# A change to a kernel

A Trainium2 kernel in Tile. Each change is traced through the code before it is run; then its result is given, and at the end why.

## The inputs

From the reference program:

~~~python
D_MODEL = 1024
BATCH = 1
SEQ = 256
DEPTH = 1
HEAD_DIM = 64
FOX_HEADS = D_MODEL // 2 // HEAD_DIM
RWKV_HEADS = D_MODEL // 2 // HEAD_DIM
FOX_WIDTH = FOX_HEADS * HEAD_DIM
RWKV_WIDTH = RWKV_HEADS * HEAD_DIM
D_MIX = FOX_WIDTH + RWKV_WIDTH
Q_BLOCK = 128
RMS_EPS = 1e-6
LNX_EPS = 64e-5
DECAY_LORA = max(32, int(round(1.8 * D_MODEL ** 0.5 / 32)) * 32)
ICLR_LORA = max(32, int(round(1.8 * D_MODEL ** 0.5 / 32)) * 32)
GATE_LORA = max(32, int(round(0.6 * D_MODEL ** 0.8 / 32)) * 32)
FOX_SPLITS = [FOX_WIDTH, FOX_WIDTH, FOX_WIDTH, FOX_WIDTH, FOX_HEADS, FOX_HEADS, FOX_HEADS]
RWKV_SPLITS = [RWKV_WIDTH, RWKV_WIDTH, RWKV_WIDTH, DECAY_LORA, ICLR_LORA, GATE_LORA]
FOX_COLS = sum(FOX_SPLITS)
RWKV_COLS = sum(RWKV_SPLITS)
D_IN_PROJ = FOX_COLS + RWKV_COLS
FORGET_BIAS_MEAN = 3.0
N_EXPERTS = 64
N_GROUPS = 8
TOPK_GROUPS = 4
TOP_K = 6
D_EXPERT = 256
D_SHARED = 256
ROUTED_SCALE = 2.5
EXPERT_BLOCK = 256
GROUP_HEADS = 4
N_GROUPS_2 = 4
N_IN = sum(IN_SIZES)
def setup_inputs(seed=0):
    out = dict(first_inputs(seed))
    for name, value in second_inputs(seed + 1).items():
        if name != "x":
            out[name + "_2"] = value
    return out
def setup_inputs(seed=0):
    import zlib
    import numpy as np
    out = dict(_drawn_inputs(seed))
    spreads = {}
    factors = {'fox_qn_g': 3.002,
     'fox_kn_g': 3.23,
     'rw_decay_up': 12.095,
     'mlstm_norm_2': 3.22,
     'hgrn_norm_2': 3.206,
     'ffn_conv_b_2': 8.0,
     'fox_on_g': 3.223,
     'rw_lnx_g': 3.026,
     'rw_lnx_b': 5.112}
    for name, (base, spread) in spreads.items():
        noise = np.random.default_rng([zlib.crc32(name.encode()), seed]).standard_normal(out[name].shape)
        drawn = base * np.exp(spread * noise) if base else spread * noise
        out[name] = jnp.asarray(drawn.astype(out[name].dtype))
    for name, factor in factors.items():
        out[name] = (out[name] * factor).astype(out[name].dtype)
    return out
~~~

## The kernel

This version passes the check below. Parts that the changes do not touch are left out, as marked.

~~~python
import math
from contextlib import ExitStack
import numpy as np
import concourse.bass as bass
import concourse.tile as tile
from concourse import mybir
F32 = mybir.dt.float32
F32R = mybir.dt.float32r
BF = mybir.dt.bfloat16
I32 = mybir.dt.int32
AF = mybir.ActivationFunctionType
OP = mybir.AluOpType
AX = mybir.AxisListType
PSUM = bass.MemoryType.PSUM
T = 256
D = 1024
NK = D // 128
C = 64
EPS = 1e-6
LNX_EPS = 64e-5
EXPM05 = float(np.exp(np.float64(-0.5)))
NEG = -1e30
# ... lines 23 to 30 stand in the diff
NF2 = 22
MAGIC = float(0x5F1FFFF9)
STEPS = ((0.703952253, 0.703952253 * 2.38924456), (0.5, 1.5))
class Pack:
    def __init__(self):
        self.at = {}
# ... lines 37 to 41 left out
        self.at[name] = (self.n, cols.shape[1])
# ... lines 43 to 58 left out
IN2 = [("mq", 0), ("mk", 256), ("mv", 512), ("mo", 768), ("cb", 1032), ("cc", 1288), ("ch", 1544), ("aq", 1800),
       ("ak", 2056), ("av", 2312), ("hq", 2568), ("hf", 2824), ("hi", 3080), ("hg", 3336)]
UNITS2 = ["hf", "hq", "hi", "hg", "mq", "mk", "mv", "mo", "aq", "ak", "av", "cb", "cc", "ch"]
# ... lines 62 to 68 left out
def const_pack():
    p = Pack()
    i = np.arange(128)
    p.add("ident", np.eye(128))
# ... lines 73 to 118 left out
    for n, at in IN2:
# ... lines 120 to 133 left out
def layout(x):
    x = {k: np.asarray(v) for k, v in x.items()}
    o = {}
    cp, pp = const_pack(), param_pack(x)
# ... lines 138 to 151 left out
    lora = np.zeros((128, 2, 3, 256), np.float32)
    at = lambda w: np.asarray(w).reshape(-1, 2, 256)
# ... lines 154 to 160 left out
    at = dict(IN2)
# ... lines 162 to 187 left out
    return o, cp.at, pp.at
class Prog:
    def __init__(self, tc, ctx, a, out, cat, pat, dbg=None):
        self.tc, self.nc, self.ctx, self.a, self.out = tc, tc.nc, ctx, a, out
        self.cat, self.pat, self.dbg = cat, pat, dbg
        self.n = 0
    def pool(self, name, bufs=1, space=None, ctx=None, side=None):
        kw = {"space": space} if space is not None else {}
        if side:
            kw["side"] = side
        kw["reuse_waits"] = "tile"
        return (ctx or self.ctx).enter_context(self.tc.tile_pool(name=name, bufs=bufs, **kw))
    def cst(self, name, i=0, n=None):
        o, w = self.cat[name]
        return self.consts[:, o + i:o + (w if n is None else i + n)]
    def par(self, name, i=0, n=1):
        o, w = self.pat[name]
        return self.params[:, o + i:o + i + n]
    def weights(self, src, n=2048):
        if self.pending:
            return self.pending.pop(0)
        ring = self.rings[self.turn % len(self.rings)]
# ... lines 210 to 213 left out
    def ahead(self, *srcs):
        w = [self.weights(src, src.shape[-1]) for src in srcs]
        self.pending = w
    def more(self, name, n, ctx=None):
        r = self.pool(name, bufs=n, ctx=ctx, side="right")
# ... lines 219 to 221 left out
        self.rings, self.turn = self.rings[:-n], 0
    def split(self, h, l, x, eng=None):
        self.nc.scalar.copy(h, x)
        self.tt(l, x, h.bitcast(F32), OP.subtract, eng)
    def show(self, name, ap):
        if self.dbg and name in self.dbg:
# ... lines 228 to 234 stand in the diff
    def ts(self, o, x, s1, s2, op0, op1=OP.bypass, eng=None):
        (eng or self.nc.vector).tensor_scalar(out=o, in0=x, scalar1=s1, scalar2=s2, op0=op0, op1=op1)
    def stt(self, o, x, s, y, op0, op1):
        self.nc.vector.scalar_tensor_tensor(out=o, in0=x, scalar=s, in1=y, op0=op0, op1=op1)
    def act(self, o, x, f, bias=None, scale=1.0, accum=None):
        kw = {} if accum is None else {"accum_out": accum}
        if bias is None:
            bias = 0.0
        self.nc.scalar.activation(o, x, f, bias=bias, scale=scale, **kw)
    def rsqrt(self, x):
# ... lines 245 to 247 left out
        self.ts(y.bitcast(I32), x.bitcast(I32), -0.5, MAGIC, OP.mult, OP.add)
        for i, (u, v) in enumerate(STEPS):
            self.ts(h[:, i], x, -u, None, OP.mult)
        for i, (u, v) in enumerate(STEPS):
            if n <= 2:
                for j in range(n):
                    c = slice(j, j + 1)
                    self.stt(t[:, c], y[:, c], h[:, i, c], y[:, c], OP.mult, OP.mult)
# ... lines 256 to 258 left out
            self.stt(y, t, v, y, OP.add, OP.mult)
        return y
    def gemm(self, w, nchunks, hT, evac, nk=NK, width=256):
        wv = w[:, :nk * width].rearrange("p (k n) -> p k n", k=nk)
        h = hT if callable(hT) else lambda k: hT[:, k, :]
        for c in range(0, nchunks, 2):
            m = min(2, nchunks - c)
            ps = self.ps("mm")
# ... lines 267 to 276 left out
            ps = self.ps("mm")
# ... lines 278 to 281 left out
    def mm3(self, ps, wv, x, nk):
        for k in range(nk):
            if k % 4 == 0:
                m = wv.shape[2]
                wh = self.sp.tile([128, 4, 128], F32R, tag="wh", name="wh")[:, :, :m]
                wl = self.sp.tile([128, 4, 128], F32R, tag="wl", name="wl")[:, :, :m]
                self.split(wh, wl, wv[:, k:k + 4], self.nc.gpsimd if self.alt else None)
                if self.alt is not None:
                    self.alt = not self.alt
            xh, xl = x(k)
            self.mm(ps, wh[:, k % 4, :], xh, start=k == 0, stop=False)
            self.mm(ps, wh[:, k % 4, :], xl, start=False, stop=False)
            self.mm(ps, wl[:, k % 4, :], xh, start=False, stop=k == nk - 1)
    def setup(self):
        nc, a = self.nc, self.a
        cp = self.pool("const")
        self.params = cp.tile([128, a["params"].shape[1]], F32, name="params")
        nc.scalar.dma_start(self.params, a["params"])
        self.consts = cp.tile([128, a["consts"].shape[1]], F32, name="consts")
        nc.scalar.dma_start(self.consts, a["consts"])
        self.ident = self.cst("ident")
# ... lines 303 to 309 stand in the diff
        self.idb = cp.tile([128, 128], BF, name="idb")
        nc.vector.tensor_copy(self.idb, self.ident)
        self.cmb = cp.tile([128, 128], BF, name="cmb")
        nc.vector.tensor_copy(self.cmb, self.cst("cmask"))
        self.cmbT = cp.tile([128, 128], BF, name="cmbT")
        self.tt(self.cmbT, self.cst("before"), self.ident, OP.add)
        self.ts(self.cmbT, self.cmbT, -NEG, NEG, OP.mult, OP.add)
    def ada(self, j):
        ps = self.ps("mm")
# ... lines 319 to 323 left out
        row = self.wk.tile([128, 512], F32, tag="sq", name="row", bufs=self.nsq)
        self.nc.scalar.copy(row, ps)
        pt = self.ps("mm")
        for q in range(4):
            self.nc.tensor.transpose(pt[:, 128 * q:128 * (q + 1)], row[:, 128 * q:128 * (q + 1)], self.ident)
        self.tt(self.mod[:, 16 * j:16 * (j + 1)].rearrange("p (i q) -> p i q", i=4),
                pt.rearrange("p (q i r) -> p i q r", q=4, i=4)[:, :, :, 0],
# ... lines 331 to 340 stand in the diff
        for b in range(2):
            self.mm(ps[:, b:b + 1], s[:, 0, 128 * b:128 * b + 128], self.ones[:, 0:1])
        x = self.wk.tile([128, 8], F32, tag="nx", name="nx", bufs=3)[:, :2]
        self.ts(x, ps[:, 0:2], 1.0 / D, EPS, OP.mult, OP.add)
        y = self.rsqrt(x)
        dg = self.wk.tile([128, 2, 128], F32, tag="dg", name="dg", bufs=1)
        for b in range(2):
            self.ts(dg[:, b], self.ident, y[:, b:b + 1], None, OP.mult)
            self.mm(ps[:, T + 128 * b:T + 128 * b + 128], self.ones, dg[:, b])
        return ps[:, T:]
    def head_rsqrt(self, sq, f):
        ps = self.ps()
        for b in range(2):
            for c in range(2):
                o = 4 * b + 2 * c
                self.mm(ps[:, o:o + 2], sq[:, c, 128 * b:128 * b + 128], self.cst("blk2"))
        x = self.wk.tile([128, 8], F32, tag="nx", name="nx", bufs=3)
        f(x, ps[:, 0:8])
        y = self.rsqrt(x)
        for b in range(2):
            self.nc.tensor.transpose(ps[0:4, T + 128 * b:T + 128 * b + 128], y[:, 4 * b:4 * b + 4], self.ident)
        yT = self.wk.tile([4, T], F32, tag="nT", name="nT")
        self.nc.scalar.copy(yT, ps[0:4, T:])
        pr = self.ps()
        for c in range(2):
            self.mm(pr[:, T * c:T * c + T], self.cst("sel4", 128 * c, 128)[0:4], yT)
        return pr.rearrange("p (k t) -> p k t", k=2)
    def head_rstd(self, x, F, eps):
        sq = F("sq")
        self.act(sq, x, AF.Square)
        return self.head_rsqrt(sq, lambda o, ps: self.ts(o, ps, 1.0 / 64, eps, OP.mult, OP.add))
    def phase_a(self):
# ... lines 373 to 380 stand in the diff
            big = self.pool("rwkvA", bufs=1, ctx=first)
# ... lines 382 to 403 stand in the diff
            mu = self.params[:, o:o + 15]
            self.ts(omu, mu, -1.0, 1.0, OP.mult, OP.add)
            def shifted(dst, i, p=128):
                def f(ps):
                    self.act(dst, ps[:p], AF.Identity, scale=omu[:p, i:i + 1])
                    self.stt(dst[:, 1:], ps[:p, :T - 1], mu[:p, i:i + 1], dst[:, 1:], OP.mult, OP.add)
# ... lines 410 to 417 stand in the diff
                    return ev[c](ps)
                shifted(g1, 14, 32)(ps)
                self.act(faa[32:64], ps[32:64], AF.Identity, bias=self.par("fb")[32:64])
# ... lines 421 to 437 stand in the diff
            self.ts(self.oka, self.par("k_a", 0, 4), -1.0, 1.0, OP.mult, OP.add)
            self.qg = fb.tile([128, 4], F32, name="qg")
            self.ts(self.qg, self.par("qn", 0, 4), 0.125, None, OP.mult)
            self.act(wa[0:64], wa[0:64], AF.Tanh)
# ... lines 442 to 454 stand in the diff
            nc.scalar.dma_start(self.xT, self.a["xT"].rearrange("p (k t) -> p k t", k=NK))
            self.ck = late.tile([128, 4, T], F32, name="ck")
            self.cv = late.tile([128, 2, 512], F32, name="cv")
            self.memory(fb)
            self.more("ringX", RINGX)
# ... lines 460 to 463 left out
            if self.dbg and "catT" in self.dbg:
                for i in range(4):
                    nc.sync.dma_start(self.dbg["catT"][:, 2 * i:2 * i + 2, :], cat[i])
            yh = fb.tile([128, NK, T], F32R, tag="xh", name="yh")
            yl = fb.tile([128, NK, T], F32R, tag="xl", name="yl")
            for i in range(4):
                self.split(yh[:, 2 * i:2 * i + 2, :], yl[:, 2 * i:2 * i + 2, :], cat[i])
            for u in range(4):
                w = self.weights(self.a["w_out"][u])
                def ev2(c, ps, u=u):
                    d = 2 * u + c
                    self.stt(self.xT[:, d, :], ps, self.mod[:, 16 + d:17 + d], self.xT[:, d, :], OP.mult, OP.add)
                self.gemm3(w, 2, lambda k: (yh[:, k, :], yl[:, k, :]), ev2)
            self.show("x1T", self.xT)
    def rwkv(self, big, fb, wa, g0, g1, r, k, v, hf):
        nc = self.nc
        fl = lambda t: t.rearrange("p k t -> p (k t)")
        F = lambda nm: big.tile([128, 2, T], F32, tag="F", bufs=NF, name=nm)
        E = lambda nm, sh: big.tile([128] + sh, F32, tag="E", bufs=NE, name=nm)
# ... lines 483 to 502 stand in the diff
                                     initial=0.0, op0=OP.mult, op1=OP.add)
        self.act(Ep, G, AF.Exp, scale=-EXPM05)
        self.act(Em, G, AF.Exp, scale=EXPM05)
        sq, kk = F("sq"), F("kk")
        for c in range(2):
            self.act(sq[:, c, :], k[:, c, :], AF.Square, scale=par("k_k", c))
        rn = self.head_rsqrt(sq, lambda o, ps: self.ts(o, ps, 1e-24, None, OP.max))
        for c in range(2):
            self.stt(kk[:, c, :], k[:, c, :], par("k_k", c), rn[:, c, :], OP.mult, OP.mult)
        kp = F("kp")
        for c in range(2):
            self.ts(kp[:, c, :], av[:, c, :], par("k_a", c), self.oka[:, c0 + c:c0 + c + 1], OP.mult, OP.add)
        self.tt(kp, kp, k, OP.mult)
        bv = F("bv")
        for c in range(2):
            self.stt(bv[:, c, :], r[:, c, :], par("r_k", c), kp[:, c, :], OP.mult, OP.mult)
        ps = self.ps()
        self.mm(ps, self.cst("blk64"), bv)
        self.tt(fl(bv), ps, fl(v), OP.mult)
        AR, BK = E("AR", [8, 2, C]), E("BK", [8, 2, C])
        EC = big.tile([128, 8], F32, tag="EC", name="EC", bufs=2)
        nc.vector.tensor_copy(EC, B4(Ep)[:, :, C - 1])
        self.stt(AR[:, :, 0, 1:], B4(kk)[:, :, 1:], -1.0, B4(Ep)[:, :, :C - 1], OP.mult, OP.mult)
        self.ts(AR[:, :, 0, 0:1], B4(kk)[:, :, 0:1], -1.0, None, OP.mult)
        self.tt(AR[:, :, 1, :], B4(r), B4(Ep), OP.mult)
        self.tt(kk, kk, av, OP.mult)
# ... lines 529 to 531 left out
        ECb = EC[:, :, None].to_broadcast([128, 8, C])
# ... lines 533 to 535 left out
        for nm, src in (("v", v), ("b", Bp), ("k", Kp)):
            dst = big.tile([128, 2, 256], F32, tag="F", bufs=NF, name="tok" + nm)
            ps = self.ps()
            for b in range(2):
                for c in range(2):
                    o = 256 * b + 128 * c
                    nc.tensor.transpose(ps[:, o:o + 128], src[:, c, 128 * b:128 * b + 128], self.ident)
            nc.scalar.copy(fl(dst), ps)
            tok[nm] = dst
        LT = [E("LT0", [2, 2, 4, C]), E("LT1", [2, 2, 4, C])]
        stm = self.cst("stmask")
        for h in range(4):
            fp = slice(64 * (h % 2), 64 * (h % 2) + 64)
            ps = self.ps()
            for cp in range(2):
                for half in range(2):
                    b = (h // 2) * 4 + 2 * cp + half
                    tp = slice(64 * half, 64 * half + 64)
                    for x in range(2):
                        self.mm(ps[tp, cp * 256 + x * 128:cp * 256 + x * 128 + 128], BK[fp, b, x, :],
                                AR[fp, b].rearrange("p x s -> p (x s)"))
            self.tt(LT[h // 2][:, h % 2].rearrange("p c (x y) s -> p (c x) (y s)", x=2),
                    ps.rearrange("p (a b) -> p a b", a=4), stm[:, None, :].to_broadcast([128, 4, 128]), OP.mult)
        lt = lambda tp, h, cp, x: LT[h // 2][tp, h % 2, cp, x, :]
        LD = big.tile([128, 8, 16], F32, tag="LD", name="LD", bufs=2)
        L4 = F("L4").rearrange("p k t -> p (k t)").rearrange("p (a b s) -> p a b s", a=8, b=4)
        for i in range(2):
            self.tt(L4[:, 4 * i:4 * i + 4], LT[i][:, :, :, 0, :].rearrange("p h c (b s) -> p (h c) b s", b=4),
                    self.cst("blk16")[:, None, :, None].to_broadcast([128, 4, 4, 16]), OP.mult)
        self.tt(L4[:, :, 0:2, :], L4[:, :, 0:2, :], L4[:, :, 2:4, :], OP.add)
        self.tt(LD, L4[:, :, 0, :], L4[:, :, 1, :], OP.add)
        MC = big.tile([128, 8, 16], F32, tag="MC", name="MC", bufs=2)
        nc.vector.tensor_copy(MC, self.cst("id16")[:, None, :].to_broadcast([128, 8, 16]))
        for j in range(15, 0, -1):
            n = 16 - j
            row = self.wk.tile([128, 8, 16], F32, tag="row", name="rowj")
            rw = row[:, :, :n]
# ... lines 573 to 624 stand in the diff
            cp, half = c // 2, c % 2
            tp = slice(64 * half, 64 * half + 64)
            S0, S1 = Sb[c % 2], Sb[(c + 1) % 2]
            rhs = big.tile([128, 4, C], F32, tag="rhs", name="rhs", bufs=2)
            U = big.tile([128, 4, C], F32, tag="U", name="U", bufs=2)
            ps, pu, py = self.ps(), self.ps(), self.ps()
            for pr in range(2):
                if c:
                    self.mm(ps[tp, 128 * pr:128 * pr + 128], AR[:, pr * 4 + c, 0, :], fl(S0[:, pr]), start=pr == 0,
                            stop=False)
            for h in range(4):
                self.mm(ps[tp, 64 * h:64 * h + 64], lt(tp, h, cp, 2), tok["v"][tp, cp, 64 * h:64 * h + 64],
# ... lines 637 to 643 stand in the diff
                    self.mm(py[:, 64 * pr:64 * pr + 64], fl(S0[:, pr]), AR[:, pr * 4 + c, 1, :], start=pr == 0,
                            stop=False)
            for h in range(4):
                fp = slice(64 * (h % 2), 64 * (h % 2) + 64)
                o = py[fp, 64 * (h // 2):64 * (h // 2) + 64]
                self.mm(o, tok["v"][tp, cp, 64 * h:64 * h + 64], lt(tp, h, cp, 3), start=not c and h < 2, stop=False)
                self.mm(o, U[tp, h, :], lt(tp, h, cp, 1), start=False)
            nc.scalar.copy(yT[:, :, C * c:C * c + C], py[:, :128].rearrange("p (k s) -> p k s", k=2))
            if c < 3:
                pn = self.ps()
                for h in range(4):
                    fp = slice(64 * (h % 2), 64 * (h % 2) + 64)
                    o = pn[fp, 64 * (h // 2):64 * (h // 2) + 64]
                    hs = slice(64 * h, 64 * h + 64)
                    self.mm(o, tok["k"][tp, cp, hs], tok["v"][tp, cp, hs], start=h < 2, stop=False)
                    self.mm(o, tok["b"][tp, cp, hs], U[tp, h, :], start=False)
                pv = pn[:, :128].rearrange("p (k s) -> p k s", k=2)
                for hh in range(2):
                    fp = slice(64 * hh, 64 * hh + 64)
                    if c:
                        SE = big.tile([128, 2, C], F32, tag="SE", name="SE", bufs=2)
                        self.tt(SE[fp], S0[fp, :, hh, :],
                                EC[fp].rearrange("p (k c) -> p k c", c=4)[:, :, c:c + 1].to_broadcast([64, 2, C]),
                                OP.mult)
# ... lines 668 to 673 stand in the diff
        rst = self.head_rstd(yT, F, LNX_EPS)
# ... lines 675 to 683 stand in the diff
        fr = slice(32, 64)
        self.act(e[fr], faa[fr], AF.Abs)
        self.act(e[fr], e[fr], AF.Exp, scale=-1.0)
        self.act(e[fr], e[fr], AF.Ln, bias=self.cst("one")[fr])
        self.stt(e[fr], faa[fr], 0.0, e[fr], OP.min, OP.subtract)
        self.cum = fb.tile([128, T], F32, name="fcum")
        one = self.wk.tile([128, T], F32, tag="hk", name="f1", bufs=3)
        nc.vector.memset(one[fr], 1.0)
        nc.vector.tensor_tensor_scan(out=self.cum[fr], data0=one[fr], data1=e[fr], initial=0.0, op0=OP.mult,
                                     op1=OP.subtract)
        self.act(faa[64:128], faa[64:128], AF.Sigmoid)
    def fox(self, fb, faa, x, hf):
        nc = self.nc
        fl = lambda t: t.rearrange("p k t -> p (k t)")
        F = lambda nm: fb.tile([128, 2, T], F32, tag="G", bufs=NG, name=nm)
        k, q, v, g = (F("f" + n) for n in "kqvg")
        for u, t in enumerate((k, q, v, g)):
            w = self.weights(self.a["w_in"][6 + 4 * hf + u])
            self.gemm3(w, 2, x, lambda c, ps: self.act(t[:, c, :], ps, AF.Sigmoid if t is g else AF.Copy))
        cum = self.cum
        for t, r0 in ((k, 64), (v, 96)):
            df = F("fdf")
            self.tt(df[:, :, 1:], t[:, :, :T - 1], t[:, :, 1:], OP.subtract)
            self.ts(df[:, :, 0:1], t[:, :, 0:1], -1.0, None, OP.mult)
            ps = self.ps()
            for c in range(2):
                for hh in range(2):
                    h = r0 + 4 * hf + 2 * c + hh
                    self.mm(ps[64 * hh:64 * hh + 64, T * c:T * c + T],
                            self.ident[r0:r0 + 8, h:h + 1].to_broadcast([8, 64]), faa[r0:r0 + 8])
            self.tt(fl(df), ps, fl(df), OP.mult)
            self.tt(t, t, df, OP.add)
        for t, gn in ((q, self.qg), (k, self.par("kn", 0, 4))):
            rs = self.head_rstd(t, F, EPS)
            for c in range(2):
                d = 2 * hf + c
                self.stt(t[:, c, :], t[:, c, :], gn[:, d:d + 1], rs[:, c, :], OP.mult, OP.mult)
        ps = self.ps()
        for b in range(2):
            for c in range(2):
                o = 256 * b + 128 * c
                nc.tensor.transpose(ps[:, o:o + 128], v[:, c, 128 * b:128 * b + 128], self.ident)
        vt = F("tokf")
        nc.scalar.copy(fl(vt), ps)
        oT = F("foT")
        for c in range(2):
            hp = 2 * hf + c
            po = self.ps()
            for hh in range(2):
                h = 2 * hp + hh
                fp = slice(64 * hh, 64 * hh + 64)
                def bias(ps, n):
                    sel = self.ident[32:40, 32 + h:33 + h].to_broadcast([8, 128])
                    self.mm(ps[:, :n], sel, cum[32:40, :n], start=False, stop=False)
                ptile = self.attend(q[fp, c, :], k[fp, c, :], bias)
                self.pv(po[fp, :T], ptile, vt, 2 * c + hh)
            nc.scalar.copy(oT[:, c, :], po[:, :T])
# ... lines 741 to 749 stand in the diff
        st = self.wk.tile([128, 4], F32, tag="st", name="st", bufs=6)
        nc.vector.tensor_reduce(out=st[:, 0:1], in_=src, axis=AX.X, op=OP.max, negate=True)
        P = self.wk.tile([128, T], F32, tag="P", name="P", bufs=4)[:, :n]
        self.act(P, ps, AF.Exp, bias=st[:, 0:1], accum=st[:, 1:2])
        nc.vector.reciprocal(out=st[:, 2:3], in_=st[:, 1:2])
        self.ts(P, P, st[:, 2:3], None, OP.mult)
        return P
    def attend(self, qT, kT, bias, rel=None):
        nc = self.nc
        pt = self.ps()
        for qb in range(2):
            n = 128 * (qb + 1)
            ps = self.ps()
            self.mm(ps[:, :n], qT[:, 128 * qb:128 * qb + 128], kT[:, :n], stop=rel is not None)
            if rel is None:
                bias(ps, n)
                self.mm(ps[:, n - 128:n], self.idb, self.cmb, start=False)
                P = self.softmax(ps[:, :n], ps[:, :n])
            else:
                s = self.wk.tile([128, T], F32, tag="S", name="S", bufs=2)
                self.tt(s[:, :n], ps[:, :n], rel[:, T - n:], OP.add)
                P = self.softmax(s[:, :n], s[:, :n])
            for kb in range(qb + 1):
                o = 256 if kb else 128 * qb
                nc.tensor.transpose(pt[:, o:o + 128], P[:, 128 * kb:128 * kb + 128], self.ident)
        PT = self.wk.tile([128, 384], F32, tag="PT", name="PT", bufs=3)
        nc.vector.tensor_copy(PT, pt[:, :384])
        return PT
    def pv(self, o, PT, vt, h):
        hs = slice(64 * h, 64 * h + 64)
        self.mm(o, vt[:, 0, hs], PT[:, 0:256], stop=False)
        self.mm(o[:, 128:256], vt[:, 1, hs], PT[:, 256:384], start=False)
    def phase_b(self):
        nc = self.nc
        ctx = ExitStack()
        with ctx:
            self.psum, self.banks = self.pool("psumB", space=PSUM, ctx=ctx), {"mm": 2, "ps": 2}
            self.pacc = self.pool("pacc", space=PSUM, bufs=1, ctx=ctx)
            self.wk, self.nsq = self.pool("wkB", bufs=2, ctx=ctx), 2
            bb = self.pool("bigB", bufs=1, ctx=ctx)
            ip = self.cst("iota")
            rw = bb.tile([128, NK, 64], F32, name="rw")
            nc.scalar.dma_start(rw, self.a["router"].rearrange("p (k e) -> p k e", k=NK))
            rs = bb.tile([128, T], F32, name="rs2")
            nc.scalar.copy(rs, self.rms(self.xT))
            gs = bb.tile([128, 8], F32, name="gs2")
            self.stt(gs, self.mod[:, 32:40], 1.0, self.par("n2g", 0, 8), OP.add, OP.mult)
            def normed():
                h2 = self.wk.tile([128, NK, T], F32, tag="xg", name="h2")
                for k in range(NK):
                    self.stt(h2[:, k, :], self.xT[:, k, :], gs[:, k:k + 1], rs, OP.mult, OP.mult)
                    self.act(h2[:, k, :], h2[:, k, :], AF.Identity, bias=self.mod[:, 24 + k:25 + k])
# ... lines 802 to 805 left out
            for b in range(2):
                for q in range(2):
                    ps = self.ps()
                    for i in range(4):
                        nc.tensor.transpose(ps[:, 128 * i:128 * i + 128], h2[:, 4 * q + i, 128 * b:128 * b + 128],
                                            self.ident)
                    o = slice(512 * q, 512 * q + 512)
                    nc.scalar.copy(hh[:, b, o], ps)
                    self.tt(hl[:, b, o], ps, hh[:, b, o].bitcast(F32), OP.subtract)
            R = self.route(bb, h2, rw)
            acc = [self.pacc.tile([128, 2, T], F32, tag=f"acc{i}", name=f"acc{i}") for i in range(4)]
            sT = self.wk.tile([128, 2, T], F32, tag="sq", name="sT", bufs=self.nsq)
            sg = self.wk.tile([128, 2, T], F32, tag="sq", name="sgs", bufs=self.nsq)
# ... lines 819 to 834 left out
    def route(self, bb, h2, rw):
        nc = self.nc
        iota = self.cst("iota")
        ps = self.ps()
        for k in range(NK):
            self.mm(ps[:64, :T], rw[:, k, :], h2[:, k, :], start=k == 0, stop=k == NK - 1)
        sc = self.wk.tile([128, 2, T], F32, tag="sq", name="sc", bufs=self.nsq)[:64]
        self.act(sc[:, 0], ps[:64, :T], AF.Sigmoid)
        self.ts(sc[:, 1], sc[:, 0], self.par("rb")[:64], None, OP.add)
        W = {n: bb.tile([128, 2, 64], F32, name="r" + n) for n in ("sc", "sel", "m", "w", "p", "c0", "c1", "lw", "t")}
        mb = bb.tile([128, 2, 64], BF, name="rmb")
        bef = bb.tile([128, 2, 128], BF, name="rbef")
        nc.vector.tensor_copy(bef[:, 0], self.cst("before"))
        nc.vector.memset(bef[:, 1], 1.0)
        pt = self.ps()
# ... lines 850 to 856 left out
        for b in range(2):
# ... lines 858 to 861 left out
            gs = bb.tile([128, 3, 8], F32, tag="gsc", name="gsc", bufs=2)
# ... lines 863 to 868 left out
            oh = self.wk.tile([128, 64, 6], F32, tag="sq", name="oh", bufs=self.nsq)
# ... lines 870 to 893 left out
        ps = self.ps()
# ... lines 895 to 902 left out
        gt = self.wk.tile([128, 64, 7], F32, tag="sq", name="gt7", bufs=self.nsq)
# ... lines 904 to 910 left out
        of, nf = (t.rearrange("p i g -> p (i g)") for t in (o, nt))
        E = bb.tile([128, 3, 64], F32, name="rE")
# ... lines 913 to 922 left out
        for b in range(2):
            p, m, c0, c1, lw, t = (W[n][:, b] for n in ("p", "m", "c0", "c1", "lw", "t"))
# ... lines 925 to 942 left out
        W.update(E=E, eidx=eidx, left=left)
# ... lines 944 to 948 left out
    def experts(self, g, R, hh, hl, acc, bb):
# ... lines 950 to 954 left out
        for b in range(2):
            c0, c1 = e4(R["c0"][:, b]), e4(R["c1"][:, b])
# ... lines 957 to 965 left out
        ps = self.ps()
# ... lines 967 to 998 left out
        pg = [self.ps("mm"), self.ps("mm")]
# ... lines 1000 to 1017 left out
        for n in range(2):
            py = [self.ps("mm"), self.ps("mm")]
# ... lines 1020 to 1035 left out
    def leftovers(self, R, normed, acc, bb):
# ... lines 1037 to 1040 left out
        with tc.For_i(0, n, 1) as g:
            h2 = normed()
            for i in range(4):
# ... lines 1044 to 1046 left out
                lb = self.ps("mm")
# ... lines 1048 to 1055 left out
                sT = self.wk.tile([128, 2, T], F32, tag="sq", name="xsT", bufs=self.nsq)
                for f in range(2):
                    pg, pu = self.ps(), self.ps()
# ... lines 1059 to 1078 left out
    def memory(self, fb):
        nc = self.nc
        mT = self.weights(self.a["memT"]).rearrange("p (k t) -> p k t", k=NK)
        rs = self.rms(mT)
        mh = fb.tile([128, NK, T], F32R, tag="xh", name="mh")
        ml = fb.tile([128, NK, T], F32R, tag="xl", name="ml")
        for k in range(NK):
            t = self.wk.tile([128, T], F32, tag="hk", name="hk", bufs=3)
            self.stt(t, mT[:, k, :], self.par("memn", k), rs, OP.mult, OP.mult)
            self.split(mh[:, k, :], ml[:, k, :], t)
        for u in range(2):
            self.gemm3(self.weights(self.a["ck"][u]), 2, lambda k: (mh[:, k, :], ml[:, k, :]),
                       lambda c, ps: nc.scalar.copy(self.ck[:, 2 * u + c, :], ps))
        acc = [self.ps("mm"), self.ps("mm")]
        for k in range(NK):
            if k % 4 == 0:
                wv = self.weights(self.a["cv"][:, 512 * k:512 * k + 2048]).rearrange("p (k n) -> p k n", k=4)
            wh = self.sp.tile([128, 512], F32R, tag="wh", name="vh")
            wl = self.sp.tile([128, 512], F32R, tag="wl", name="vl")
            self.split(wh, wl, wv[:, k % 4, :])
            for b in range(2):
                o = slice(128 * b, 128 * b + 128)
# ... lines 1101 to 1103 left out
        for b in range(2):
            nc.scalar.copy(self.cv[:, b, :], acc[b])
    def scaled(self, gain, pool):
        xh = pool.tile([128, NK, T], F32R, tag="xh", name="xh")
        xl = pool.tile([128, NK, T], F32R, tag="xl", name="xl")
        for k in range(NK):
            g = gain[:, k:k + 1]
            self.act(xh[:, k, :], self.xT[:, k, :], AF.Identity, scale=g)
            self.stt(xl[:, k, :], self.xT[:, k, :], g, xh[:, k, :].bitcast(F32), OP.mult, OP.subtract)
        return lambda k: (xh[:, k, :], xl[:, k, :])
    def prenorm(self, gain, pool):
        x = self.scaled(self.par(gain, 0, 8), pool)
        rs = pool.tile([128, T], F32, tag="rs", name="rs")
        self.nc.vector.tensor_copy(rs, self.rms(self.xT))
        return x, rs
    def postadd(self, h, gain):
        rs = self.rms(h)
        for k in range(NK):
            self.stt(h[:, k, :], h[:, k, :], self.par(gain, k), rs, OP.mult, OP.mult)
            self.tt(self.xT[:, k, :], self.xT[:, k, :], h[:, k, :], OP.add, self.nc.gpsimd if k % 2 else None)
    def phase_c(self):
        nc = self.nc
        fl = lambda t: t.rearrange("p k t -> p (k t)")
        ctx = ExitStack()
        with ctx:
            self.psum, self.banks = self.pool("psumC", space=PSUM, ctx=ctx), {"mm": 3, "ps": 5}
            self.wk, self.nsq = self.pool("wkC", bufs=2, ctx=ctx), 3
            self.sp = self.pool("spC", bufs=3, ctx=ctx)
            mix = ExitStack()
            with mix:
                cc = self.pool("bigC", bufs=1, ctx=mix)
                self.mixer(cc)
            cc = self.pool("bigD", bufs=1, ctx=ctx)
            self.cross(cc)
            self.show("x4T", self.xT)
        ctx = ExitStack()
        with ctx:
            self.psum, self.banks = self.pool("psumF", space=PSUM, ctx=ctx), {"mm": 4}
            self.pacc = self.pool("paccF", space=PSUM, bufs=1, ctx=ctx)
            self.wk, self.nsq = self.pool("wkF", bufs=2, ctx=ctx), 3
            self.sp = self.pool("spF", bufs=4, ctx=ctx)
            self.ffn(self.pool("bigF", bufs=1, ctx=ctx))
            if self.out is not None:
                nc.sync.dma_start(self.out, fl(self.xT))
    def mixer(self, cc):
        nc = self.nc
        fl = lambda t: t.rearrange("p k t -> p (k t)")
        F = lambda nm: cc.tile([128, 2, T], F32, tag="F", bufs=6, name=nm)
# ... lines 1152 to 1159 left out
        self.tt(rel[:, :, 128:], wv[:, :, 128:], self.cst("cmask")[:, None, :].to_broadcast([128, 4, 128]), OP.add,
                nc.gpsimd)
        xn = self.scaled(self.fgm, cc)
        rs = cc.tile([128, T], F32, name="rs12")
        nc.vector.tensor_copy(rs, self.rms(self.xT))
        for k in range(NK):
            self.stt(self.xT[:, k, :], self.xT[:, k, :], self.par("fg", k), rs, OP.mult, OP.mult)
        self.show("x2T", self.xT)
        self.tt(rs, self.rms(self.xT), rs, OP.mult)
        X = {}
        def ev(n):
            t, b = X[n], "b_" + n
            def f(c, ps):
                o, bias = t[:, c, :], self.par(b, c)
                self.tt(o, ps, rs, OP.mult)
                if n in ("mk", "aq"):
                    self.ts(o, o, bias, 0.125, OP.add, OP.mult)
                elif n in ("hf", "mo"):
                    self.act(o, o, AF.Sigmoid, bias=bias)
                elif n in ("hq", "hg"):
                    sg = self.wk.tile([128, T], F32, tag="hk", name="sg", bufs=3)
                    self.act(sg, o, AF.Sigmoid, bias=bias)
# ... lines 1182 to 1192 left out
        Y = [y8[:, 2 * i:2 * i + 2, :] for i in range(4)]
        units(*UNITS2[:4])
        self.hgrn(cc, F, X, Y[3])
        ps = self.ps("mm")
# ... lines 1197 to 1217 left out
        yh = cc.tile([128, NK, T], F32R, tag="xh", name="yh")
        yl = cc.tile([128, NK, T], F32R, tag="xl", name="yl")
# ... lines 1220 to 1227 left out
        ps = self.ps()
# ... lines 1229 to 1235 left out
    def hgrn(self, cc, F, X, Y):
# ... lines 1237 to 1253 left out
        keep = cc.tile([128, 4, 128], F32, name="keep2")
        nc.gpsimd.memset(keep, 1.0)
        nc.gpsimd.memset(keep[:, :, 0:1], 0.0)
        fl = lambda t: t.rearrange("p k t -> p (k t)")
# ... lines 1258 to 1262 left out
        W = [cc.tile([128, 4, 128], F32, name=f"hW{b}") for b in range(3)]
# ... lines 1264 to 1325 left out
    def headnorm(self, Y, F, gain, gate):
        rs = self.head_rstd(Y, F, EPS)
# ... lines 1328 to 1337 left out
        self.act(lf, lf, AF.Ln, bias=self.cst("one")[0:4])
# ... lines 1339 to 1396 left out
    def cross(self, cc):
        nc = self.nc
        xn, rs = self.prenorm("crpre", cc)
# ... lines 1400 to 1404 left out
        for h in range(4):
            pt = self.ps()
# ... lines 1407 to 1429 left out
    def ffn(self, cc):
        nc = self.nc
        xn, rs = self.prenorm("ffpre", cc)
# ... lines 1433 to 1449 left out
            ps = self.ps("mm")
# ... lines 1451 to 1471 left out
def body(tc, a, out, cat, pat, dbg=None, upto=99):
# ... lines 1473 to 1480 left out
def kernel(**inputs):
    import concourse.bacc as _bacc
    from concourse.bass_utils import run_bass_kernel_spmd as _run
    arrays, cat, pat = layout(inputs)
# ... lines 1485 to 1493 left out
~~~

## The check

Each version is built for the chip and then run in the instruction-level simulator with its race detector on. The run must end, and the outputs must be finite and agree with the reference within bounds. A version can fail by a data race, a semaphore race, a deadlock, NaN or inf, wrong values, a read of memory that it has not written, or a refusal by the build. The simulator fills memory that was never written with NaN and refuses most reads of bytes that still belong to an earlier tile. Tile gives a tile its slot at its first write; tiles of one tag take their slots in the order in which the code first writes them, while other ready work may be reordered; a deadlock over slots is found when the kernel is built.

## Change 1, to the kernel above

~~~diff
--- before.py
+++ after.py
@@ -23,8 +23,8 @@
 RING = 4
 RINGX = 4
 RINGY = 4
-NF = 17
-NE = 9
+NF = 16
+NE = 8
 NG = 9
 LEVELS = (64, 32, 16, 8, 4)
 F_MIN = 1.5e-8
@@ -228,7 +228,8 @@
             self.nc.sync.dma_start(self.dbg[name], ap)
     def mm(self, o, l, r, start=True, stop=True):
         self.nc.tensor.matmul(o, l, r, start=start, stop=stop, skip_group_check=True)
-    def ps(self, tag="ps"):
+    def ps(self, tag=None):
+        tag = tag or self.tag
         return self.psum.tile([128, 512], F32, tag=tag, name=tag, bufs=self.banks[tag])
     def tt(self, o, x, y, op, eng=None):
         (eng or self.nc.vector).tensor_tensor(out=o, in0=x, in1=y, op=op)
@@ -303,7 +304,7 @@
         self.ones = self.cst("ones")
         self.cp = cp
         self.rings, self.turn, self.alt = [self.pool("ring", bufs=RING)] * RING, 0, None
-        self.pending = []
+        self.pending, self.tag = [], "ps"
         self.mod = cp.tile([128, 48], F32, name="mod")
         self.fgm = cp.tile([128, 8], F32, name="fgm")
         self.tt(self.fgm, self.par("fg", 0, 8), self.par("mixpre", 0, 8), OP.mult)
@@ -331,10 +332,11 @@
                 self.par("ada_b", 16 * j, 16).rearrange("p (i q) -> p i q", i=4), OP.add)
     def rms(self, xT):
         s = self.wk.tile([128, 2, T], F32, tag="sq", name="sq0", bufs=self.nsq)
-        self.act(s, xT[:, 0:2, :], AF.Square)
+        x = xT if callable(xT) else lambda k: xT[:, k:k + 2, :]
+        self.act(s, x(0), AF.Square)
         for k in range(2, NK, 2):
             sq = self.wk.tile([128, 2, T], F32, tag="sq", name="sq", bufs=self.nsq)
-            self.act(sq, xT[:, k:k + 2, :], AF.Square)
+            self.act(sq, x(k), AF.Square)
             self.tt(s, s, sq, OP.add)
         self.tt(s[:, 0], s[:, 0], s[:, 1], OP.add)
         ps = self.ps("mm")
@@ -373,8 +375,8 @@
         nc = self.nc
         ctx = ExitStack()
         with ctx:
-            self.psum, self.banks = self.pool("psumA", space=PSUM, ctx=ctx), {"mm": 2, "ps": 6}
-            self.wk, self.nsq = self.pool("wkA", bufs=2, ctx=ctx), 3
+            self.psum, self.banks = self.pool("psumA", space=PSUM, ctx=ctx), {"mm": 2, "ps": 4, "fx": 2}
+            self.wk, self.nsq = self.pool("wkA", bufs=2, ctx=ctx), 2
             self.sp = self.pool("spA", bufs=3, ctx=ctx)
             fb = self.pool("foxA", bufs=1, ctx=ctx)
             first = ExitStack()
@@ -382,22 +384,25 @@
             cc = fb.tile([128, 8], F32, name="cc")
             self.act(cc, self.par("c", 0, 8), AF.Sigmoid)
             self.tt(cc, cc, self.par("c", 0, 8), OP.mult)
-            x0 = fb.tile([128, NK, T], F32, tag="cat", name="x0")
-            nc.scalar.dma_start(x0, self.a["xT"].rearrange("p (k t) -> p k t", k=NK))
+            x0 = [big.tile([128, 2, T], F32, tag="F", bufs=NF, name=f"x0{i}") for i in range(4)]
+            for i in range(4):
+                nc.scalar.dma_start(x0[i], self.a["xT"][:, 2 * T * i:2 * T * (i + 1)].rearrange("p (k t) -> p k t", k=2))
             self.cz = fb.tile([128, 8, 32], F32, name="cz")
             nc.vector.memset(self.cz, 0.0)
             nc.vector.tensor_copy(self.cz[:, :, 0], cc)
+            rs = self.rms(lambda k: x0[k // 2])
+            for i in range(4):
+                for k in range(2):
+                    self.stt(x0[i][:, k, :], x0[i][:, k, :], self.par("n1g", 2 * i + k), rs, OP.mult, OP.mult)
             self.ada(0)
             xh = fb.tile([128, NK, T], F32R, tag="xh", name="xh")
             xl = fb.tile([128, NK, T], F32R, tag="xl", name="xl")
-            rs = self.rms(x0)
             gs = fb.tile([128, 8], F32, name="gs1")
-            self.stt(gs, self.mod[:, 8:16], 1.0, self.par("n1g", 0, 8), OP.add, OP.mult)
+            self.ts(gs, self.mod[:, 8:16], 1.0, None, OP.add)
             for k in range(NK):
-                t = self.wk.tile([128, T], F32, tag="hk", name="hk", bufs=3)
-                self.stt(t, x0[:, k, :], gs[:, k:k + 1], rs, OP.mult, OP.mult)
-                self.act(xh[:, k, :], t, AF.Identity, bias=self.mod[:, k:k + 1])
-                self.stt(xl[:, k, :], t, self.mod[:, k:k + 1], xh[:, k, :].bitcast(F32), OP.add, OP.subtract)
+                t = x0[k // 2][:, k % 2, :]
+                self.ts(t, t, gs[:, k:k + 1], self.mod[:, k:k + 1], OP.mult, OP.add)
+                self.split(xh[:, k, :], xl[:, k, :], t)
             x = lambda k: (xh[:, k, :], xl[:, k, :])
             omu = fb.tile([128, 15], F32, name="omu")
             o = self.pat["mu_rkv"][0]
@@ -410,8 +415,8 @@
                 return f
             wa = big.tile([128, T], F32, name="wa")
             g0 = big.tile([128, T], F32, name="g0")
-            g1 = big.tile([32, T], F32, name="g1")
             faa = fb.tile([128, T], F32, name="faa")
+            g1 = faa[:32]
             ev = [shifted(wa, 12), shifted(g0, 13), None]
             def misc(c, ps):
                 if c < 2:
@@ -421,17 +426,16 @@
                 self.act(faa[64:128], ps[64:128], AF.Identity)
             self.gemm3(self.weights(self.a["w_misc0"]), 2, x, misc)
             self.gemm3(self.weights(self.a["w_misc1"], 1024), 1, x, lambda c, ps: misc(2, ps), width=128)
-            R = lambda nm: big.tile([128, 2, T], F32, tag="F", bufs=NF, name=nm)
             def krv(hf):
                 out = []
                 for u, i in enumerate((4, 0, 8)):
-                    t = R("krv"[u] + str(hf))
+                    t = big.tile([128, 2, T], F32, tag="K", bufs=6, name="krv"[u] + str(hf))
                     self.gemm3(self.weights(self.a["w_in"][3 * hf + u]), 2, x,
                                lambda c, ps: shifted(t[:, c, :], i + 2 * hf + c)(ps))
                     out.append(t)
                 return out
-            k0, r0, v0 = krv(0)
-            self.keep = big.tile([128, 8, C], F32, tag="keep", name="keep")
+            krvs = [krv(0), krv(1)]
+            self.keep = big.tile([128, 8, C], BF, tag="keep", name="keep")
             nc.gpsimd.memset(self.keep, 1.0)
             nc.gpsimd.memset(self.keep[:, :, 0:1], 0.0)
             self.oka = big.tile([128, 4], F32, name="oka")
@@ -442,13 +446,13 @@
             self.act(g0, g0, AF.Sigmoid)
             self.act(g1, g1, AF.Sigmoid)
             cat = [None] * 4
-            self.mixed = fb.tile([128, NK, T], F32, tag="cat", name="cat")
-            cat[2] = self.rwkv(big, fb, wa, g0, g1, r0, k0, v0, 0)
-            k1, r1, v1 = krv(1)
-            cat[3] = self.rwkv(big, fb, wa, g0, g1, r1, k1, v1, 1)
+            for hf, (k, r, v) in enumerate(krvs):
+                cat[2 + hf] = self.rwkv(big, fb, wa, g0, g1, r, k, v, hf)
             self.foxgate(fb, faa)
+            self.tag = "fx"
             for hf in range(2):
                 cat[hf] = self.fox(fb, faa, x, hf)
+            self.tag = "ps"
             first.close()
             late = self.pool("late", side="right")
             self.xT = late.tile([128, NK, T], F32, name="xT")
@@ -483,20 +487,17 @@
         B4 = lambda t: t.rearrange("p k (c s) -> p (k c) s", s=C)
         c0 = 2 * hf
         par = lambda nm, c: self.par(nm, c0 + c)
-        sgw, av, gt = F("sgw"), F("av"), F("gt")
-        lora = big.tile([128, 768], F32, tag="E", bufs=NE, name="lora")
-        nc.scalar.dma_start(lora, self.a["lora"][:, 768 * hf:768 * hf + 768])
-        pw, pa, pg = self.ps(), self.ps(), self.ps()
+        sgw, av = F("sgw"), F("av")
+        lora = big.tile([128, 256], F32, tag="lora", name="lora")
+        nc.scalar.dma_start(lora, self.a["lora"][:, 768 * hf:768 * hf + 256])
+        pw, pa = self.ps(), self.ps()
         for c in range(2):
             f = 128 * c
             o = slice(T * c, T * c + T)
             self.mm(pw[:, o], lora[0:64, f:f + 128], wa[0:64])
             self.mm(pa[:, o], lora[64:128, f:f + 128], wa[64:128])
-            self.mm(pg[:, o], lora[:, 256 + f:384 + f], g0, stop=False)
-            self.mm(pg[:, o], lora[0:32, 512 + f:640 + f], g1, start=False)
             self.act(sgw[:, c, :], pw[:, o], AF.Sigmoid, bias=par("w0", c))
             self.act(av[:, c, :], pa[:, o], AF.Sigmoid, bias=par("a0", c))
-        nc.scalar.copy(fl(gt), pg)
         G, Ep = F("G"), F("Ep")
         Em = G
         nc.vector.tensor_tensor_scan(out=fl(G), data0=self.keep.rearrange("p a b -> p (a b)"), data1=fl(sgw),
@@ -573,52 +574,32 @@
             nc.vector.stream_shuffle(rw, MC[:, :, j:], [j if i < 16 else 16 + j for i in range(32)])
             self.tt(rw, rw, LD[:, :, j:j + 1].to_broadcast([128, 8, n]), OP.mult)
             self.tt(MC[:, :, j:], MC[:, :, j:], rw, OP.add)
-        MT = E("MT", [8, 2, 4, 16])
-        nc.gpsimd.memset(MT, 0.0)
-        b16 = self.cst("blk16")
-        for half in range(2):
-            tp = slice(64 * half, 64 * half + 64)
-            self.tt(MT[tp, :, half], MC[tp, :, None, :].to_broadcast([64, 8, 4, 16]),
-                    b16[tp, None, :, None].to_broadcast([64, 8, 4, 16]), OP.mult)
-        MTf = MT.rearrange("p a x b s -> p a (x b s)")
-        M, Z, LO = E("M", [8, 128]), E("Z", [8, 128]), E("LO", [8, 2, C])
-        for q in range(2):
+        MT, M, Z, LO = (F(n).rearrange("p k t -> p (k t)").rearrange("p (a t) -> p a t", a=8)
+                        for n in ("MT", "M", "Z", "LO"))
+        self.tt(MT.rearrange("p a (b s) -> p a b s", b=4), MC[:, :, None, :].to_broadcast([128, 8, 4, 16]),
+                self.cst("blk16")[:, None, :, None].to_broadcast([128, 8, 4, 16]), OP.mult)
+        halves = [slice(0, 64), slice(64, 128)]
+        def blocks(lhsT, rhs):
             ps = self.ps()
-            for i in range(4):
-                nc.tensor.transpose(ps[:, 128 * i:128 * i + 128], MTf[:, 4 * q + i, :], self.ident)
-            nc.scalar.copy(fl(M[:, 4 * q:4 * q + 4, :]), ps)
-        nc.gpsimd.memset(LO, 0.0)
+            for i in range(8):
+                for tp in halves:
+                    self.mm(ps[tp, 64 * i:64 * i + 64], lhsT(tp, i), rhs(tp, i))
+            return ps.rearrange("p (a t) -> p a t", a=8)
+        nc.scalar.copy(M, blocks(lambda tp, i: MT[tp, i, :], lambda tp, i: self.ident[tp, tp]))
         for lev, nm in enumerate(("off32", "off64")):
             for i in range(2):
-                for half in range(2):
-                    tp = slice(64 * half, 64 * half + 64)
-                    self.tt(LO[tp, 4 * i:4 * i + 4, half, :], LT[i][tp, :, :, 0, :].rearrange("p h c s -> p (h c) s"),
-                            self.cst(nm)[tp, None, :].to_broadcast([64, 4, C]), OP.mult)
-            for q in range(2):
-                ps = self.ps()
-                for i in range(4):
-                    a = 4 * q + i
-                    self.mm(ps[:, 128 * i:128 * i + 128], LO[:, a].rearrange("p x s -> p (x s)"), M[:, a, :])
-                nc.scalar.copy(fl(Z[:, 4 * q:4 * q + 4, :]), ps)
-            for q in range(2):
-                sl = slice(4 * q, 4 * q + 4)
-                pt = self.ps()
-                for i in range(4):
-                    a = 4 * q + i
-                    self.mm(pt[:, 128 * i:128 * i + 128], Z[:, a, :], MTf[:, a, :])
-                if lev == 0:
-                    px = self.ps()
-                    for i in range(4):
-                        a = 4 * q + i
-                        self.mm(px[:, 128 * i:128 * i + 128], MTf[:, a, :], Z[:, a, :])
-                    mv = fl(M[:, sl])
-                    self.tt(mv, px, mv, OP.add)
-                tv = fl(MTf[:, sl])
-                self.tt(tv, pt, tv, OP.add)
-        yT = F("yT")
+                self.tt(LO[:, 4 * i:4 * i + 4, :], LT[i][:, :, :, 0, :].rearrange("p h c s -> p (h c) s"),
+                        self.cst(nm)[:, None, :].to_broadcast([128, 4, C]), OP.mult)
+            nc.scalar.copy(Z, blocks(lambda tp, i: LO[tp, i, :], lambda tp, i: M[tp, i, :]))
+            pt = blocks(lambda tp, i: Z[tp, i, :], lambda tp, i: MT[tp, i, :])
+            if lev == 0:
+                px = blocks(lambda tp, i: MT[tp, i, :], lambda tp, i: Z[tp, i, :])
+                self.tt(M, px, M, OP.add)
+            self.tt(MT, pt, MT, OP.add)
+        yT = fb.tile([128, 2, T], F32, tag="yT", bufs=2, name="yT")
         Sb = []
         for i in range(2):
-            t = big.tile([128, 2, 2, C], F32, tag=f"S{i}", name=f"S{i}")
+            t = big.tile([128, 2, 2, C], F32, tag="S", name=f"S{i}", bufs=4)
             nc.gpsimd.memset(t, 0.0)
             Sb.append(t)
         for c in range(4):
@@ -637,7 +618,7 @@
                         start=not c and h == 0)
             nc.scalar.copy(fl(rhs[tp]), ps[tp, :256])
             for h in range(4):
-                self.mm(pu[tp, 64 * h:64 * h + 64], MTf[tp, h * 2 + cp, 64 * half:64 * half + 64], rhs[tp, h, :])
+                self.mm(pu[tp, 64 * h:64 * h + 64], MT[tp, h * 2 + cp, :], rhs[tp, h, :])
             nc.vector.tensor_copy(fl(U[tp]), pu[tp, :256])
             for pr in range(2):
                 if c:
@@ -668,6 +649,13 @@
                         self.tt(S1[fp, :, hh, :], pv[fp], SE[fp], OP.add)
                     else:
                         nc.vector.tensor_copy(S1[fp, :, hh, :], pv[fp])
+        pg = self.ps()
+        lora = F("gup").rearrange("p k t -> p (k t)")
+        nc.scalar.dma_start(lora, self.a["lora"][:, 768 * hf + 256:768 * hf + 768])
+        for c in range(2):
+            f, o = 128 * c, slice(T * c, T * c + T)
+            self.mm(pg[:, o], lora[:, f:128 + f], g0, stop=False)
+            self.mm(pg[:, o], lora[0:32, 256 + f:384 + f], g1, start=False)
         ps = self.ps()
         self.mm(ps, self.cst("blk64"), yT)
         self.stt(fl(yT), ps, -1.0 / 64, fl(yT), OP.mult, OP.add)
@@ -675,9 +663,8 @@
         for c in range(2):
             self.stt(yT[:, c, :], yT[:, c, :], par("lng", c), rst[:, c, :], OP.mult, OP.mult)
             self.stt(yT[:, c, :], yT[:, c, :], par("lnb", c), bv[:, c, :], OP.add, OP.add)
-        y = self.mixed[:, 4 + c0:6 + c0, :]
-        self.tt(y, yT, gt, OP.mult)
-        return y
+            self.tt(yT[:, c, :], yT[:, c, :], pg[:, T * c:T * c + T], OP.mult)
+        return yT
     def foxgate(self, fb, faa):
         nc = self.nc
         e = fb.tile([128, T], F32, name="fe")
@@ -741,9 +728,8 @@
         rs = self.head_rstd(oT, F, EPS)
         for c in range(2):
             self.stt(oT[:, c, :], oT[:, c, :], self.par("on", 2 * hf + c), rs[:, c, :], OP.mult, OP.mult)
-        y = self.mixed[:, 2 * hf:2 * hf + 2, :]
-        self.tt(y, oT, g, OP.mult)
-        return y
+        self.tt(oT, oT, g, OP.mult)
+        return oT
     def softmax(self, ps, src):
         nc = self.nc
         n = ps.shape[1]
~~~

### Trace

1. The diff in order:
- `NF` 17 to 16, `NE` 9 to 8: slots of tags F and E.
- `ps(tag=None)` falls back on `self.tag`, set to "ps" in `setup`.
- `rms` accepts a callable.
- `phase_a`: PSUM becomes mm 2, ps 4, fx 2; `nsq` 3 to 2.
- `x0` becomes four F tiles; the norm gain is applied before `ada(0)`.
- `g1` becomes `faa[:32]`.
- k, r, v move to tag K, 6 slots, both halves up front; `keep` becomes BF.
- `self.tag = "fx"` around both `fox` calls.
- `rwkv`: small `lora`, 64x64 `blocks` in place of 128x128 work, `yT` in pool `foxA` with 2 slots, S tag with 4, gate matmul moved to the end.
- `fox` returns `oT` (tag G) instead of a slice of `mixed`.

2. Norm order. `rms(lambda k: x0[k // 2])` is asked for k = 0, 2, 4, 6 and gets x0[0] to x0[3], each [128, 2, 256]. The DMA slices are columns 0:512 up to 1536:2048 of 2048. In `rms`, is the name `x` spoiled by the later `x = self.wk.tile(...)`? That rebinding comes after the last `x(k)`, and the lambda reads `xT`. The result is (x·n1g·rs)·(1+mod)+shift, equal to the old product in exact arithmetic, and `ada(0)` precedes the first read of `mod`. The sq tag holds `s` and one `sq`, two slots, and each `sq` ends at its add. Closed.

3. `g1 = faa[:32]`. The rows written are 0:32 by `shifted(g1, 14, 32)`, 32:64 and 64:128 by the two `act` calls. The sigmoid touches 0:32; `foxgate` and `fox` read from 32 up. The gate matmul pairs `lora[0:32, ...]` with `g1`, the same partitions. No overlap.

4. K and F slots. k0, r0, v0, k1, r1, v1 are six tiles in six slots, so none waits. For F in `rwkv`, the printed list is sgw, av, G, Ep, sq, kk, kp, bv, three tok tiles, L4, MT, M, Z, LO, gup, sq, with any tiles of lines 529 to 535 unprinted. During the scan over c the printed live ones are bv, tok x3 and MT, with the rest finished. Later tiles find slots whose last readers stand earlier in the code. Nothing printed makes a cycle.

5. `blocks`. For i = 0, tp = 0:64, the output is `ps[0:64, 0:64]`; for tp = 64:128 it is `ps[64:128, 0:64]`; i = 7 ends at column 512, one bank. Do different row tiles write one bank together? They do, but row 0:64 writes partitions 0:64 and row 64:128 writes 64:128. The Trainium skill's PSUM page places the collision at bank × quadrant, and these quadrants differ. Each matmul is its own group, so cleared bits lose no sum. M starts as MT transposed through `self.ident[tp, tp]`, a 64x64 identity. Z = LOᵀM, then pt = ZᵀMT and px = MTᵀZ are the old formulas without the zero halves. LO, M, Z and MT are fully written before being read. The `pu` matmul takes `MT[tp, h * 2 + cp, :]`, 64 columns. Values hold.

6. End of `rwkv`. pg is one "ps" bank held through the blk64 `ps`, `head_rsqrt`'s `ps` and its `pr`. At most three live at once out of four. In the c loop ps, pu, py fill three, and pn comes after at least ps and pu have been read. `gup` is 512 floats, the same size as an F tile, and is loaded from columns 256:768 of the half's block, matching the old offsets. `keep` holds only 0 and 1, exact in BF. These close.

7. PSUM in `fox`, with `self.tag` equal to "fx" and `self.banks["fx"]` equal to 2. Outside the attention loop the uses are df's `ps`, `head_rsqrt`'s `ps` then `pr`, and the transposes of v. `head_rsqrt` needs `ps` until the yT copy and `pr` afterwards. Two slots serve these.

8. Is two also enough for one `c` of the attention loop? `po = self.ps()` is asked for first but gets its slot at its first write, inside `self.pv(po[fp, :T], ...)`. Trip c = 0, hh = 0:
- qb = 0: `self.mm(ps[:, :n], ...)` puts ps0 in slot A. `softmax` reads it and A is released after the Exp.
- `nc.tensor.transpose(pt[:, o:o + 128], ...)` gives pt a slot.
- qb = 1: ps1 takes the other, and is released after its Exp.
- transposes fill pt, `tensor_copy(PT, pt[:, :384])` releases it.
- `pv` writes `po[0:64, :256]`; po takes a slot.
The peak is two.

9. Trip c = 0, hh = 1. po still holds its slot, say A, because `self.pv` must write rows 64:128 and only then does `nc.scalar.copy(oT[:, c, :], po[:, :T])` read it.
- qb = 0: ps0 takes B, and is released after the Exp.
- the transpose of P writes pt for the first time; pt takes B.
- qb = 1: ps1 needs a slot at `self.mm(ps[:, :n], ...)`. A is held by po and B by pt.
pt is released only by the PT copy, which reads columns 128:384 written by the qb = 1 transposes of a P computed from ps1. po is released only by the oT copy, after the second `pv`, which reads PT. Both releases depend on ps1, so the wait is circular.

10. Could another order escape? Writing ps1 before pt would fit in two slots, but the code first writes pt at qb = 0, before ps1, and tiles of one tag keep that order. Could po be late? Its first write at hh = 0 stands before every write of hh = 1. Could the "ps" banks help? Slots belong to a tag, and `attend`, `po` and `pt` all resolve to "fx" until `self.tag = "ps"` after both halves. The former pool gave this code six slots. The cycle stands on every schedule.

11. The rest. `cat[0]` keeps one G slot through hf = 1; k, q, v, g, vt, oT, sq and cat[0] make eight of nine. The two `yT` slots of `foxA` cover `cat[2]` and `cat[3]`. SBUF in phase A: dropped are 2 K (F), 4 K (E), 8 K (cat), 1 K (g1), 1 K (keep) and 2 K (sq), 18 KiB; added are 12 K (K), 4 K (yT), 1 K (lora) and 2 K (S), 19 KiB. Growth is about 1 KiB and the total cannot be formed.

12. Weighing. The arithmetic changes and the smaller tags hold in the printed lines. The certain fault is "fx" with two slots where po, pt and ps1 must be live together, on the first head pair. The build's slot allocation should find this cycle before anything runs; the small SBUF growth is the only rival. The forecast is a deadlock.

Verdict before the run: it deadlocks (chance of passing: 4 in 100).

### Result

The version deadlocked.

~~~text
DeadlockException: Deadlock detected!
Tile w_2989 (needed by I-2990, InstDMACopy from kernel.py::212) is waiting for a slot of tag 'w' (without tag= or offset=, a tile's tag is its name) of pool 'ring' (bufs=4); all of that tag's slots are held by w_2477, w_2546, w_2852, w_2920.
Tile mm_2479 (needed by I-2484, InstMatmult from kernel.py::230) is waiting for a slot of tag 'mm' (without tag= or offset=, a tile's tag is its name) of pool 'psumA' (bufs=2); all of that tag's slots are held by mm_2341, mm_2410.
Tile wh_2528 (needed by I-2530, InstTensorCopy from kernel.py::224) is waiting for a slot of tag 'wh' (without tag= or offset=, a tile's tag is its name) of pool 'spA' (bufs=3); all of that tag's slots are held by wh_2480, wh_2496, wh_2512.
Tile fx_2231 (needed by I-2232, InstMatmult from kernel.py::230) is waiting for a slot of tag 'fx' (without tag= or offset=, a tile's tag is its name) of pool 'psumA' (bufs=2); all of that tag's slots are held by fx_2190, fx_2219.
Tile w_3276 (needed by I-3277, InstDMACopy from kernel.py::212) is waiting for a slot of tag 'w' (without tag= or offset=, a tile's tag is its name) of pool 'ringX' (bufs=4); all of that tag's slots are held by w_3177, w_3183, w_3189, w_3195.
Tile w_3812 (needed by I-3813, InstDMACopy from kernel.py::212) is waiting for a slot of tag 'w' (without tag= or offset=, a tile's tag is its name) of pool 'ringY' (bufs=4); all of that tag's slots are held by w_3210, w_3216, w_3222, w_3228.
If the tiles on a line above must be live at the same time, raise bufs= for their tag or give some of them another tag.
  line 1475, in kernel: with tile.TileContext(nc) as tc:
~~~

## Trying a fix

Step 9 of the trace found this: `fx_2231` is ps1, and the holders `fx_2190` and `fx_2219` are po and pt, in `psumA` with `bufs=2`. A third fx bank is needed; all eight PSUM banks are shared out, so it comes from "ps", which needs only three.

~~~diff
--- before.py
+++ after.py
@@ -376,5 +376,5 @@
         ctx = ExitStack()
         with ctx:
-            self.psum, self.banks = self.pool("psumA", space=PSUM, ctx=ctx), {"mm": 2, "ps": 4, "fx": 2}
+            self.psum, self.banks = self.pool("psumA", space=PSUM, ctx=ctx), {"mm": 2, "ps": 3, "fx": 3}
             self.wk, self.nsq = self.pool("wkA", bufs=2, ctx=ctx), 2
             self.sp = self.pool("spA", bufs=3, ctx=ctx)
~~~

Three fx slots hold po, pt and ps1 together, so ps1 can be written and the chain ends; the total stays eight banks. With three ps slots, the scan's ps is read before pu starts, leaving pu, py and pn; the tail keeps pg beside `head_rsqrt`'s ps and pr. The `w`, `mm` and `wh` waits likely follow from the stalled attention. The remaining risk is an SBUF overflow or a value fault that the deadlock hid. Chance of passing: 86 in 100.

The patched version passed the check.

The patch cures the fault for the check: three `fx` slots hold po, pt and ps1 together, and nothing behind the stalled waits failed once they cleared. It was not run on a chip. The change keeps its separate `fx` tag. The price is one `ps` bank, so the RWKV scan, which can use four, has less room for overlap. The count of three `fx` slots rested on printed lines. That "ps" needs only three rested partly on left-out lines of `rwkv` (529 to 531 and 533 to 535). The pass bears both out.

## Why change 1 failed

The deciding rule comes from the message and the language's slot allocation: tiles of one tag share its `bufs` slots, and a new tile waits until one is released. Before the change, the same `attend` lines drew on six `ps` slots, so po, pt and the second score tile always had room together.

On a chip. The build stops while the instructions are being ordered, so no program exists and nothing reaches a chip.

The trace in hindsight. Steps 9 and 10 decided it: the first names three tiles for two slots, and the second rightly excludes another order.

Step 4 rested partly on left-out lines (529 to 535), and step 11 could form no total for SBUF. The message lists no F, E, K, G or S tag and no shortage of SBUF. The patched version passed with all those counts unchanged, so neither doubt hid a second fault. Its pass also shows that three `ps` banks are enough.

To carry over. When a change moves a routine to a tag with fewer slots, count the tiles of that tag that must be live together on every trip of its loops, including a tile such as `po` carried over from an earlier trip. A peak that fits on the first head does not settle the second.
